# A change to a kernel

A Trainium2 kernel in Tile for eight cores. Each change is traced through the code before it is run; then its result is given, and at the end why.

## The inputs

From the reference program:

~~~python
D_MODEL = 1024
BATCH = 1
SEQ = 1024
DEPTH = 1
GRID_W = 64
MEM_LEN = 256
BRANCH_W = D_MODEL // 2
N_BRANCH = 3
DN_HEADS = 4
DN_HEAD_DIM = BRANCH_W // DN_HEADS
DN_CHUNK = 64
CONV_W = 5
CONV_PAD = CONV_W // 2
ATT_HEADS = 8
ATT_KV_HEADS = 2
ATT_GROUP = ATT_HEADS // ATT_KV_HEADS
ATT_HEAD_DIM = BRANCH_W // ATT_HEADS
ROPE_AXIS_DIM = ATT_HEAD_DIM // 2
ROPE_PAIRS = ROPE_AXIS_DIM // 2
ROPE_THETA = 10000.0
Q_BLOCK = 128
X_HEADS = 4
X_HEAD_DIM = BRANCH_W // X_HEADS
D_FF = 4 * D_MODEL
EPS = 1e-6
DN_QKV_COLS = 3 * BRANCH_W
DN_Z_COLS = BRANCH_W
DN_BETA_COLS = 2 * DN_HEADS
DN_ALPHA_COLS = 2 * DN_HEADS
ATT_Q_COLS = ATT_HEADS * ATT_HEAD_DIM
ATT_KV_COLS = ATT_KV_HEADS * ATT_HEAD_DIM
X_Q_COLS = X_HEADS * X_HEAD_DIM
GATE_COLS = N_BRANCH * D_MODEL
IN_SPLITS = (DN_QKV_COLS, DN_Z_COLS, DN_BETA_COLS, DN_ALPHA_COLS, ATT_Q_COLS, ATT_KV_COLS, ATT_KV_COLS, X_Q_COLS, GATE_COLS)
IN_COLS = sum(IN_SPLITS)
~~~

The reference program's inputs, by name, type and shape, before any split over the cores:

~~~text
x: bfloat16 [1, 1024, 1024]
mem: bfloat16 [1, 256, 1024]
mix_norm_w: bfloat16 [1, 1024]
w_in: bfloat16 [1, 1024, 6416]
dn_conv_w: bfloat16 [1, 5, 1536]
dn_a_log: bfloat16 [1, 2, 4]
dn_dt_bias: bfloat16 [1, 2, 4]
dn_norm_w: bfloat16 [1, 128]
q_norm_w: bfloat16 [1, 64]
k_norm_w: bfloat16 [1, 64]
mem_norm_w: bfloat16 [1, 1024]
w_mem_kv: bfloat16 [1, 1024, 1024]
w_branch: bfloat16 [1, 3, 512, 1024]
w_out: bfloat16 [1, 1024, 1024]
ffn_norm_w: bfloat16 [1, 1024]
w_up: bfloat16 [1, 1024, 4096]
w_down: bfloat16 [1, 4096, 1024]
final_norm_w: bfloat16 [1024]
~~~

## The kernel

This version passes the check below. Parts that the changes do not touch are left out, as marked.

~~~python
import numpy as np
import ml_dtypes
import concourse.bass as bass
from concourse import mybir
from concourse.libnrt import PhysicalAddress, get_dma_mask_from_physical, logical_to_physical_core_id
F32 = mybir.dt.float32
BF = mybir.dt.bfloat16
ACT = mybir.ActivationFunctionType
ALU = mybir.AluOpType
AX = mybir.AxisListType
GROUPS = [list(range(8))]
EPS = 1e-6
def input_shard_spec():
    return {}
def _tables():
    bf = ml_dtypes.bfloat16
    p = np.arange(128)
    eye = np.eye(128, dtype=np.float32)
    rev = eye[::-1].copy()
    le = (p[:, None] <= p[None, :]).astype(np.float32)
    gt = (p[:, None] > p[None, :]).astype(np.float32)
    ones = np.ones((128, 128), np.float32)
# ... lines 23 to 29 left out
    cb = np.concatenate([eye, rev, ones, le, gt, np.tile(neg, (1, 4))] + masks, axis=1).astype(bf)
# ... lines 31 to 38 left out
        ss = np.stack([s, -s], 2).reshape(1024, 64)
# ... lines 40 to 46 left out
def blk(j):
    return slice(j * 128, (j + 1) * 128)
def flat(ap):
    return ap.rearrange("p a b -> p (a b)")
def tri(ap, a):
    return ap.rearrange("p (a b) -> p a b", a=a)
def kernel(tc, ins, outs):
# ... lines 54 to 57 left out
    pid = nc.partition_id()
# ... lines 59 to 61 left out
    def pool(name, side, **kw):
        with tc.using_default_side(side):
            cm = tc.sbuf_pool(name=name, **kw)
            return cm, cm.__enter__()
    cst_cm, cst = pool("cst", left, bufs=1)
    wst_cm, wst = pool("wst", left, bufs=5)
    p1b_cm, p1b = pool("p1b", right, bufs=1)
    p1a_cm, p1a = pool("p1a", left, bufs=1)
    ps_cm = tc.psum_pool(name="ps", bufs=1)
    ps = ps_cm.__enter__()
    def PM(nm, dt=F32):
        return ps.tile([128, 512 if dt == F32 else 1024], dt, tag="mm", bufs=4, name=nm)
    def PF(nm, dt=F32):
        return ps.tile([128, 512 if dt == F32 else 1024], dt, tag="fl", bufs=4, name=nm)
    mm = nc.tensor.matmul
    tp = nc.tensor.transpose
    tt = nc.vector.tensor_tensor
    stt = nc.vector.scalar_tensor_tensor
    ts = nc.vector.tensor_scalar
    act = nc.scalar.activation
    gtt = nc.gpsimd.tensor_tensor
    def row8(ap):
        return ap.unsqueeze(1).to_broadcast([128, 8, 128])
    def col(ap, n=8, m=128):
        return ap.unsqueeze(2).to_broadcast([128, n, m])
    one1 = cst.tile([1, 2], F32, name="one1")
    nc.vector.memset(one1[:], 1.0)
    act(one1[:, 1:2], one1[:, 0:1], ACT.Sqrt)
    perm = cst.tile([128, 128], BF, name="perm")
    nc.sync.dma_start(out=perm[:], in_=perm_d[bass.ds(dr, 1), :, :].rearrange("o p f -> p (o f)"))
    cb = cst.tile([128, 2048], BF, name="cb")
    ident, revI, ones_b = cb[:, 0:128], cb[:, 128:256], cb[:, 256:384]
    ULb, UGb = cb[:, 384:512], cb[:, 512:640]
    neg4 = cb[:, 640:1152]
    def lmask(l):
        return cb[:, 1152 + 128 * l:1280 + 128 * l]
    wqkv = [p1a.tile([128, 8, 128], BF, name="wqkv%d" % i) for i in range(3)]
    pc = p1a.tile([128, 3, 516], BF, name="pc")
    diag = p1a.tile([128, 3, 5, 128], BF, name="diag")
    xT = p1a.tile([128, 8, 1024], BF, name="xT")
    R = p1a.tile([128, 514], F32, name="R")
    wxq = p1a.tile([128, 8, 128], BF, name="wxq")
    qr = p1a.tile([128, 16, 64], BF, name="qr")
    rows = p1a.tile([39, 128], BF, name="rows")
# ... lines 106 to 109 left out
    scb = cst.tile([128, 2], BF, name="scb")
    scal = cst.tile([128, 4], F32, name="scal")
    nc.scalar.dma_start(out=scb[:, 0:1], in_=ins["dn_a_log"][0, bass.ds(dr, 1), bass.ds(hd, 1)].to_broadcast([128, 1]))
    nc.scalar.dma_start(out=scb[:, 1:2], in_=ins["dn_dt_bias"][0, bass.ds(dr, 1), bass.ds(hd, 1)].to_broadcast([128, 1]))
    nc.scalar.dma_start(out=scal[:, 0:1], in_=flag_d[bass.ds(dr, 1), :].to_broadcast([128, 1]))
    qkw = cst.tile([128, 2, 64], F32, name="qkw")
    nc.gpsimd.dma_start(out=qkw[:, 0], in_=ins["q_norm_w"][0:1, :].to_broadcast([128, 64]))
    nc.gpsimd.dma_start(out=qkw[:, 1], in_=ins["k_norm_w"][0:1, :].to_broadcast([128, 64]))
    def wcols(c0, n):
        return w_in[0, :, bass.ds(c0, n)].rearrange("(k p) c -> p k c", p=128)
    xts = []
    xbig = [wst.tile([128, 4, 1024], BF, tag="w", name="xt") for _ in range(2)]
    for j in range(8):
        t = xbig[j // 4][:, j % 4]
        nc.sync.dma_start(out=t, in_=x[0, bass.ds((j + dr * (7 - 2 * j)) * 128, 128), :])
        xts.append(t)
        if j == 1:
            nc.sync.dma_start(out=cb[:, 0:384], in_=cb_d[:, 0:384])
        if j == 4:
            nc.sync.dma_start(out=wqkv[1][:], in_=wcols(hd * 128 + 512, 128))
    watt = p1a.tile([128, 8, 194], BF, name="watt")
    nc.sync.dma_start(out=watt[:, :, 0:64], in_=wcols(pid * 64 + 2064, 64))
    nc.sync.dma_start(out=watt[:, :, 64:128], in_=wcols((pid // 4) * 64 + 2576, 64))
    nc.sync.dma_start(out=watt[:, :, 128:192], in_=wcols((pid // 4) * 64 + 2704, 64))
    nc.sync.dma_start(out=watt[:, :, 192:193], in_=wcols(dr * 4 + hd + 2048, 1), allow_slow_non_contiguous=True)
    nc.sync.dma_start(out=watt[:, :, 193:194], in_=wcols(dr * 4 + hd + 2056, 1), allow_slow_non_contiguous=True)
    cf = cst.tile([128, 512], F32, name="cf")
    nc.sync.dma_start(out=cf[:], in_=cf_d[:, :])
    U_le, U_gt, ones_f, ident_f = [cf[:, blk(i)] for i in range(4)]
    nc.sync.dma_start(out=cb[:, 384:2048], in_=cb_d[:, 384:2048])
    rope = p1a.tile([128, 2, 8, 64], F32, name="rope")
    xown = cst.tile([128, 1024], BF, name="xown")
    mts = [p1b.tile([128, 1024], BF, tag="memt", bufs=2, name="memt") for _ in range(2)]
    wkv = p1b.tile([128, 8, 256], BF, name="wkv")
    xsel = cst.tile([128, 256], BF, name="xsel")
    dnw = cst.tile([128, 128], BF, name="dnw")
    fnw = cst.tile([128, 1024], BF, name="fnw")
    def late_loads(tok):
        def ld(dst, src, c):
            nc.gpsimd.tensor_copy(c, tok)
            nc.sync.dma_start(out=dst, in_=src)
        ld(rope[:].rearrange("p a b c -> p (a b c)"), rope_d[bass.ds(dr, 1), :, :].rearrange("o p f -> p (o f)"), rope[0:1, 0, 0, 0:1])
        ld(wqkv[0][:], wcols(hd * 128, 128), wqkv[0][0:1, 0, 0:1])
        ld(wqkv[2][:], wcols(hd * 128 + 1024, 128), wqkv[2][0:1, 0, 0:1])
        ld(xown[:], x[0, bass.ds(pid * 128, 128), :], xown[0:1, 0:1])
        ld(wxq[:], wcols(hd * 128 + 2832, 128), wxq[0:1, 0, 0:1])
        for j in range(2):
            ld(mts[j][:], mem[0, j * 128:(j + 1) * 128, :], mts[j][0:1, 0:1])
        for a in range(2):
            ld(wkv[:, :, blk(a)], ins["w_mem_kv"][0, :, bass.ds(hd * 128 + 512 * a, 128)].rearrange("(k p) c -> p k c", p=128), wkv[0:1, 0, 128 * a:128 * a + 1])
        ld(xsel[:], xsel_d[bass.ds(pid // 4, 1), :, :].rearrange("o p f -> p (o f)"), xsel[0:1, 0:1])
        ld(dnw[:], ins["dn_norm_w"][0:1, :].to_broadcast([128, 128]), dnw[0:1, 0:1])
        ld(fnw[:], ins["final_norm_w"][:].unsqueeze(0).to_broadcast([128, 1024]), fnw[0:1, 0:1])
    gch = []
    def load_gate(after=None):
        c = len(gch)
        t = wst.tile([128, 8, 512], BF, tag="w", bufs=5, name="wg")
        c0 = 1536 if c == 0 else 3344 + 512 * (c - 1)
        if after is not None:
            nc.gpsimd.tensor_copy(t[0:1, 0, 0:1], after)
        nc.sync.dma_start(out=t[:], in_=w_in[0, :, c0:c0 + 512].rearrange("(k p) c -> p k c", p=128))
        gch.append(t)
    wbr, wo = {}, []
    def load_br(n, pl, bufs):
        t = pl.tile([128, 4, 1024], BF, tag="w", bufs=bufs, name="wb")
        src = ins["w_branch"][0, n]
        if n == 1:
            for m, h in enumerate((0, 1, 4, 5)):
                nc.sync.dma_start(out=t[0:64, m], in_=src[h * 64:h * 64 + 64, :])
                nc.sync.dma_start(out=t[64:128, m], in_=src[h * 64 + 128:h * 64 + 192, :])
        else:
            nc.sync.dma_start(out=t[:], in_=src.rearrange("(k p) c -> p k c", p=128))
        wbr[n] = t
    wup, wdn = [], []
    def load_up(pl, bufs):
        c = len(wup)
        t = pl.tile([128, 8, 512], BF, tag="w", bufs=bufs, name="wup")
        return wup.append(t), t, ins["w_up"][0, :, c * 512:(c + 1) * 512].rearrange("(k p) c -> p k c", p=128)
    def load_dn(pl, bufs):
        c = len(wdn)
        t = pl.tile([128, 4, 1024], BF, tag="w", bufs=bufs, name="wdn")
        return wdn.append(t), t, ins["w_down"][0, c * 512:(c + 1) * 512, :].rearrange("(k p) c -> p k c", p=128)
    def load(f, pl, bufs, after=None):
        _, t, src = f(pl, bufs)
        if after is not None:
            nc.scalar.copy(t[0:1, 0, 0:1], after)
        nc.sync.dma_start(out=t[:], in_=src)
    Ya = cst.tile([128, 8, 192], BF, name="Ya")
    Yo = cst.tile([128, 8, 128], BF, name="Yo")
    Ra = cst.tile([128, 8, 192], BF, name="Ra")
    Ro = cst.tile([128, 8, 128], BF, name="Ro")
    gT = cst.tile([128, 3, 8, 128], BF, name="gT")
    zs = cst.tile([128, 4, 128], BF, name="zs")
    xoT = cst.tile([128, 8, 128], BF, name="xoT")
    wvec = cst.tile([128, 39], F32, name="wvec")
    wmix, wmem, wffn = wvec[:, 0:8], wvec[:, 8:16], wvec[:, 16:24]
    nhalf = cst.tile([128, 16], F32, name="nhalf")
    nc.gpsimd.memset(nhalf[:], -0.5)
    epsc = cst.tile([128, 1], F32, name="epsc")
    nc.gpsimd.memset(epsc[:], EPS)
    nc.gpsimd.memset(pc[:, :, 0:2], 0.0)
    def rsq(o, i, n, scale):
        nc.gpsimd.tensor_scalar(o, i, scale, EPS, ALU.mult, ALU.add)
        gtt(o, o, nhalf[:, 0:n], ALU.pow)
    sm = cst.tile([128, 12, 8], F32, name="sm")
    sp, g, nal, bet, bk2, kbs, vbs = [sm[:, i] for i in range(7)]
    nc.vector.tensor_copy(scal[:, 1:3], scb[:])
    ss = cst.tile([128, 16], F32, name="ss")
    rs = cst.tile([128, 16], F32, name="rs")
    def sumsq(t, c, on_act):
        jk = p1a.tile([128, 1024], BF, tag="junk", bufs=1, name="junk")
        if on_act:
            act(jk[:], t, ACT.Square, accum_out=ss[:, c:c + 1])
        else:
            nc.vector.tensor_tensor_reduce(jk[:], t, t, 1.0, 0.0, ALU.mult, ALU.add, ss[:, c:c + 1])
    def xpose(h):
        for d2 in range(4):
            pt = PM("ptx", BF)
            for dd in range(2):
                d = d2 * 2 + dd
                for j in range(4):
                    tp(pt[:, dd * 512 + j * 128:dd * 512 + j * 128 + 128], xts[4 * h + j][:, blk(d)], perm[:])
            if h == 0 and d2 == 0:
                pw = PF("prow", BF)
                tp(pw[:, 0:39], rows[:], ident[0:39, 0:39])
                nc.vector.tensor_copy(wvec[:], pw[:, 0:39])
            for dd in range(2):
                d = d2 * 2 + dd
                o = xT[:, d, h * 512:(h + 1) * 512]
                i = pt[:, dd * 512:dd * 512 + 512]
                if dd and d2 in (1, 3):
                    act(o, i, ACT.Copy, scale=wmix[:, d:d + 1])
                else:
                    ts(o, i, wmix[:, d:d + 1], None, ALU.mult)
# ... lines 244 to 249 left out
    dgr = p1a.tile([128, 2, 5, 128], BF, tag="f4", bufs=5, name="dgr")
    rhi = cst.tile([128, 2, 8], BF, name="rhi")
# ... lines 252 to 255 left out
    xh = p1a.tile([128, 8, 2], BF, name="xh")
# ... lines 257 to 260 left out
    cv = p1b.tile([128, 3, 512], BF, name="cv")
    kR = p1b.tile([128, 512], BF, name="kR")
    qvR = p1b.tile([128, 2, 512], BF, name="qvR")
    kS = p1b.tile([128, 512], BF, name="kS")
    qvS = p1b.tile([128, 2, 512], BF, name="qvS")
    qT, kT, vT = (cv[:, 0], qvR[:, 0]), (cv[:, 1], kR[:]), (cv[:, 2], qvR[:, 1])
    def bk(t, j):
        return t[j // 4][:, blk(j % 4)]
    def pair_send(dst, src, nm):
        with tc.collective(replica_groups=GROUPS, shared_outs=[dst], sems=1, stream=nm) as cc:
            (recv,) = cc.sems
            for arm in tc.SwitchCoreId([mybir.EngineType.Pool], n=128):
                rank = arm.logical % 8
                peer = logical_to_physical_core_id(arm.logical - rank + (rank ^ 1), arm.node_id_4, trn_type="TRN2")
                to = PhysicalAddress.from_phys(peer)
                mask = get_dma_mask_from_physical(int(arm) % 128, peer)
                cc.remote_dma(dst, src, remote_sem=recv, pid=to.pnc, routing_id=to.rid, dma_engine_mask=mask)
            cc.wait_inc(recv, 16, acquire=[dst])
    def qkv_proj(i):
        pp = PF("ppq") if i == 2 else PM("ppq")
        for k in range(8):
            mm(pp[:], wqkv[i][:, k], xT[:, k, 0:512], start=k == 0, stop=k == 7)
        ph = PF("pph")
        for k in range(8):
            mm(ph[:, 0:2], wqkv[i][:, k], xh[:, k], start=k == 0, stop=k == 7)
        return pp, ph
    def qkv_fin(i, t):
        pp, ph = t
        tt(pc[:, i, 2:514], pp[:], R[:, 0:512], ALU.mult)
        tt(pc[:, i, 514:516], ph[:, 0:2], R[:, 512:514], ALU.mult)
    def conv(i, snd):
        pp = PM("ppc") if i == 1 else PF("ppc")
        for t in range(5):
            mm(pp[:], diag[:, i, t], pc[:, i, t:t + 512], start=t == 0, stop=t == 4)
        act(snd[:, ::-1], pp[:], ACT.Silu)
        act(cv[:, i], pp[:], ACT.Silu)
    kp = qkv_proj(1)
    xpose(1)
    weff = cst.tile([128, 3, 5], F32, name="weff")
    wdf = cst.tile([128, 3, 5], F32, name="wdf")
    cw3 = tri(wvec[:, 24:39], 3)
    tt(wdf[:], cw3[:, :, ::-1], cw3, ALU.subtract)
    stt(flat(weff[:]), flat(wdf[:]), scal[:, 0:1], wvec[:, 24:39], ALU.mult, ALU.add)
    for i in (1, 0, 2):
        for t in range(5):
            nc.gpsimd.tensor_scalar(diag[:, i, t], ident, weff[:, i, t:t + 1], 1.0, ALU.mult, ALU.mult)
    pp = PF("prr")
    for e in range(2):
        mm(pp[:, 0:512], ones_b, flat(dgr[:, e, 0:4]), start=e == 0, stop=e == 1)
    nc.vector.tensor_copy(R[:, 0:512], pp[:, 0:512])
    pp = PF("prr")
    for e in range(2):
        mm(pp[:, 0:2], ones_b, dgr[:, e, 4, 0:2], start=e == 0, stop=e == 1)
    nc.vector.tensor_copy(R[:, 512:514], pp[:, 0:2])
    qkv_fin(1, kp)
    conv(1, kS)
    pair_send(kR[:], kS[:], "k")
    for j in range(5, 8):
        sumsq(xts[j], j, True)
    rsq(rs[:, 5:8], ss[:, 5:8], 3, 1.0 / 1024)
    late_loads(kR[0:1, 0:1])
    for _ in range(2):
        load_gate(kR[0:1, 0:1])
    act(nal[:, 0:1], scal[:, 1:2], ACT.Exp)
    permf = p1a.tile([128, 128], F32, name="permf")
    nc.vector.tensor_copy(permf[:], perm[:])
    pp = PF("prl")
    mm(pp[:, 0:8], permf[:], rs[:, 0:8], start=True, stop=True)
    rsl = cst.tile([128, 8], F32, name="rsl")
    nc.vector.tensor_copy(rsl[:], pp[:, 0:8])
    pa = p1a.tile([128, 8, 192], F32, name="pa")
    ab = cst.tile([128, 8, 2], F32, name="ab")
    pas = []
    def pa_copy(j2):
        for jj in range(2):
            j = j2 * 2 + jj
            act(pa[:, j, :], pas[j2][:, jj * 256:jj * 256 + 192], ACT.Copy, scale=rsl[:, j:j + 1])
    for j2 in range(4):
        pp = PM("ppa")
        for jj in range(2):
            j = j2 * 2 + jj
            for k in range(8):
                mm(pp[:, jj * 256:jj * 256 + 194], xT[:, k, blk(j)], watt[:, k, :], start=k == 0, stop=k == 7)
        tt(ab[:, 2 * j2:2 * j2 + 2], tri(pp[:], 2)[:, :, 192:194], col(rsl[:, 2 * j2:2 * j2 + 2], 2, 2), ALU.mult)
        pas.append(pp)
        if j2 < 2:
            pa_copy(j2)
    act(sp, ab[:, :, 1], ACT.Softplus, bias=scal[:, 2:3])
    ts(g, sp, nal[:, 0:1], -1.0, ALU.mult, ALU.mult)
    gU = p1a.tile([128, 2, 8, 128], BF, tag="f4", bufs=5, name="gU")
    ghi = cst.tile([128, 2, 8], BF, name="ghi")
    nc.vector.tensor_copy(ghi[:, 0], g)
    tt(ghi[:, 1], g, ghi[:, 0], ALU.subtract)
    for h in range(2):
        for e in range(2):
            gi = tt(gU[:, e, 4 * h:4 * h + 4], ULb.unsqueeze(1).to_broadcast([128, 4, 128]), col(ghi[:, e, 4 * h:4 * h + 4], 4), ALU.mult)
    pg = PF("pg")
    mm(pg[:, 0:8], U_le, g, start=True, stop=True)
    mm(pg[:, 8:16], U_gt, g, start=True, stop=True)
    mm(pg[:, 16:24], ones_f, g, start=True, stop=True)
    DT = p1b.tile([128, 8, 128], BF, name="DT")
    D = p1a.tile([128, 8, 128], BF, name="D")
    eg = cst.tile([128, 24], F32, name="eg")
    act(eg[:], pg[:, 0:24], ACT.Exp)
    act(bet, ab[:, :, 0], ACT.Tanh, scale=0.5)
    ts(bet, bet, 0.5, 0.5, ALU.mult, ALU.add)
    for h in range(2):
        pp = PM("pD")
        for j in range(4):
            for e in range(2):
                mm(pp[:, blk(j)], gU[:, e, 4 * h + j], UGb, start=e == 0, stop=False)
            mm(pp[:, blk(j)], neg4[:, 0:128], ident, start=False, stop=True)
        dex = act(flat(D[:, 4 * h:4 * h + 4]), pp[:], ACT.Exp)
    with tc.issue_after(dex.ins):
        for j2 in (2, 3):
            pa_copy(j2)
    for h in range(2):
        pp = PF("pdt")
        for e in range(2):
            mm(pp[:], UGb, flat(gU[:, e, 4 * h:4 * h + 4]), start=e == 0, stop=False)
        mm(pp[:], ident, neg4, start=False, stop=True)
        act(flat(DT[:, 4 * h:4 * h + 4]), pp[:], ACT.Exp)
    for i in (0, 2):
        qkv_fin(i, qkv_proj(i))
    conv(0, qvS[:, 0])
    conv(2, qvS[:, 1])
    pair_send(qvR[:], qvS[:], "qv")
    load_gate(qvR[0:1, 0, 0:1])
    for _ in range(4):
        load_gate()
    for n in (0, 1):
        load_br(n, wst, 5)
    f4 = lambda nm: p1a.tile([128, 8, 2, 64], F32, tag="f4", bufs=5, name=nm)
    cwc, cws, qks, qn = f4("cwc"), f4("cws"), f4("qks"), f4("qn")
    for a, c in enumerate((cwc, cws)):
        for b in range(2):
            gtt(c[:, :, b], rope[:, a], qkw[:, b].unsqueeze(1).to_broadcast([128, 8, 64]), ALU.mult)
    qk = pa[:, :, 0:128].rearrange("p a (b c) -> p a b c", b=2)
    act(qks[:], qk, ACT.Square)
    ssq = cst.tile([128, 16], F32, name="ssq")
    nc.vector.tensor_reduce(ssq[:], qks[:].rearrange("p a b c -> p (a b) c"), AX.X, ALU.add)
    rsq(ssq[:], ssq[:], 16, 1.0 / 64)
    vaug = p1b.tile([128, 8, 65], BF, name="vaug")
    nc.gpsimd.tensor_copy(vaug[:, :, 0:64], pa[:, :, 128:192])
    nc.gpsimd.memset(vaug[:, :, 64:65], 1.0)
    ksq = p1a.tile([128, 2, 512], BF, tag="sq", bufs=2, name="ksq")
    nn = cst.tile([128, 16], F32, name="nn")
    kth = cst.tile([128, 16], F32, name="kth")
    kq = cst.tile([128, 8], F32, name="kq")
    GD = p1a.tile([128, 8, 128], BF, name="GD")
    L = p1b.tile([128, 8, 128], BF, name="L")
    LTm = [p1a.tile([128, 8, 128], BF, tag="sq", bufs=2, name="Lm0")]
    T = p1b.tile([128, 8, 128], BF, name="T")
    TT = p1b.tile([128, 8, 128], BF, name="TT")
    for h in range(2):
        sl = slice(4 * h, 4 * h + 4)
        tt(ksq[:, h], kT[h], kT[h], ALU.mult)
        pn = PF("pn")
        for j in range(4):
            mm(pn[:, j:j + 1], ksq[:, h, blk(j)], ones_b[:, 0:1], start=True, stop=True)
        pl = PM("plt")
        for j in range(4):
            mm(pl[:, blk(j)], kT[h][:, blk(j)], kT[h][:, blk(j)], start=True, stop=True)
        tt(flat(GD[:, sl]), pl[:], flat(D[:, sl]), ALU.mult)
        ts(nn[:, sl], pn[:, 0:4], EPS, None, ALU.add)
        nc.vector.reciprocal(kq[:, sl], nn[:, sl])
        tt(bk2[:, sl], bet[:, sl], kq[:, sl], ALU.mult)
        tt(kbs[:, sl], bk2[:, sl], eg[:, sl], ALU.mult)
        li = tt(L[:, sl], GD[:, sl], col(bk2[:, sl], 4), ALU.mult)
        tt(LTm[0][:, sl], L[:, sl], lmask(0).unsqueeze(1).to_broadcast([128, 4, 128]), ALU.mult)
        tt(T[:, sl], ident.unsqueeze(1).to_broadcast([128, 4, 128]), LTm[0][:, sl], ALU.subtract)
        pt = PM("ptt", BF)
        for j in range(4):
            tp(pt[:, blk(j)], T[:, 4 * h + j], ident)
        nc.scalar.copy(flat(TT[:, sl]), pt[:, 0:512])
    gtt(kth[:, 0:8], nn[:, 0:8], nhalf[:, 0:8], ALU.pow)
    gtt(vbs, bet, kth[:, 0:8], ALU.mult)
    nP2 = [p1b.tile([128, 8, 128], BF, tag="nP", bufs=3, name="nP") for _ in range(3)]
    def halves(t, h, b):
        v = flat(t[:, 4 * h:4 * h + 4]).rearrange("p (m t b) -> p t m b", t=2, b=b)
        return v[:, 0], v[:, 1]
    def pview(ap, b):
        return ap.rearrange("p (m b) -> p m b", b=b)
    def zero_half(l):
        for h in range(2):
            nc.gpsimd.memset(halves(nP2[l % 3], h, 1 << l)[0], 0.0)
    for l in range(1, 4):
        zero_half(l)
    for l in range(1, 7):
        m = p1b.tile([128, 8, 128], BF, tag="ltm", bufs=6, name="LTm")
        if l < 4:
            for h in range(2):
                tt(m[:, 4 * h:4 * h + 4], L[:, 4 * h:4 * h + 4], lmask(l).unsqueeze(1).to_broadcast([128, 4, 128]), ALU.mult)
        else:
            for h in range(2):
                gtt(m[:, 4 * h:4 * h + 4], L[:, 4 * h:4 * h + 4], lmask(l).unsqueeze(1).to_broadcast([128, 4, 128]), ALU.mult)
        LTm.append(m)
    def odd(ap, b, w):
        return ap.rearrange("p (m t b) -> p t m b", t=2, b=b)[:, w]
    for l in range(1, 7):
        b = 1 << l
        nP = nP2[l % 3]
        for h in range(2):
            pp = PM("pinv")
            for j in range(4):
                mm(pp[:, j * 64:j * 64 + 64], LTm[l][:, 4 * h + j], odd(TT[:, 4 * h + j], b, 1), start=True, stop=True)
            nc.scalar.mul(halves(nP, h, b)[1], pview(pp[:, 0:256], b), -1.0)
        for h in range(2):
            if l < 6:
                p3 = PM("pinv3")
                for j in range(4):
                    mm(p3[:, j * 64:j * 64 + 64], T[:, 4 * h + j], odd(nP[:, 4 * h + j], b, 1), start=True, stop=True)
                e = halves(TT, h, b)[1]
                p4 = PM("pinv2")
                for j in range(4):
                    mm(p4[:, j * 64:j * 64 + 64], nP[:, 4 * h + j], odd(T[:, 4 * h + j], b, 0), start=True, stop=True)
                tt(e, pview(p3[:, 0:256], b), e, ALU.add)
                e = halves(T, h, b)[0]
                tt(e, pview(p4[:, 0:256], b), e, ALU.add)
            else:
                p3 = PM("pinv3")
                for j in range(4):
                    mm(p3[:, j * 64:j * 64 + 64], T[:, 4 * h + j], odd(nP[:, 4 * h + j], b, 1), start=True, stop=True)
                e = halves(TT, h, b)[1]
                tt(e, pview(p3[:, 0:256], b), e, ALU.add)
        if l < 4:
            zero_half(l + 3)
    for b in range(2):
      with tc.issue_after(gi.ins):
        tt(qn[:, :, b], pa[:, :, b * 64:b * 64 + 64], tri(ssq[:], 8)[:, :, b].unsqueeze(2).to_broadcast([128, 8, 64]), ALU.mult)
    mg4 = "p a b c -> p (a b c)"
    gtt(qks[:].rearrange(mg4), qn[:].rearrange(mg4), cwc[:].rearrange(mg4), ALU.mult)
    gtt(qn[:].rearrange(mg4), qn[:].rearrange(mg4), cws[:].rearrange(mg4), ALU.mult)
    xqT = p1b.tile([128, 512], BF, name="xqT")
    pp = PF("pxq")
    for k in range(8):
        mm(pp[:], wxq[:, k], xT[:, k, 0:512], start=k == 0, stop=k == 7)
    with tc.issue_after(li.ins):
        tt(xqT[:], pp[:], R[:, 0:512], ALU.mult)
    hx = "p a b (x h c) -> p (a b x) h c"
    o5 = qr[:].rearrange("p a (x h c) -> p (a x) h c", x=2, h=2)
    t5 = qks[:].rearrange(hx, x=2, h=2)
    s5 = qn[:].rearrange(hx, x=2, h=2)
    with tc.issue_after(li.ins):
        for hh in range(2):
            tt(o5[:, :, hh], t5[:, :, hh], s5[:, :, 1 - hh], ALU.add)
    qsq = p1a.tile([128, 1024], BF, tag="sq", bufs=2, name="qsq")
    for h in range(2):
        tt(qsq[:, h * 512:(h + 1) * 512], qT[h], qT[h], ALU.mult)
    pq = PM("pnq")
    for j in range(8):
        mm(pq[:, j:j + 1], qsq[:, blk(j)], ones_b[:, 0:1], start=True, stop=True)
    ts(nn[:, 8:16], pq[:, 0:8], EPS, 128.0, ALU.add, ALU.mult)
    gtt(kth[:, 8:16], nn[:, 8:16], nhalf[:, 8:16], ALU.pow)
    with tc.issue_after(dex.ins):
        sumsq(xown[:], 10, True)
        for j in range(2):
            sumsq(mts[j][:], 8 + j, True)
    with tc.issue_after(li.ins):
        rsq(rs[:, 8:11], ss[:, 8:11], 3, 1.0 / 1024)
    xo = p1a.tile([128, 1024], BF, tag="junk", bufs=1, name="xo")
    hTo = cst.tile([128, 8, 128], BF, tag="acc", bufs=1, name="hTo")
    act(xo[:], xown[:], ACT.Copy, scale=rs[:, 10:11])
    pt = PF("pto", BF)
    for d in range(8):
        tp(pt[:, blk(d)], xo[:, blk(d)], ident)
    with tc.issue_after(li.ins):
        tt(hTo[:], tri(pt[:], 8), col(wmix), ALU.mult)
    aqT = p1b.tile([65, 1024], BF, name="aqT")
    akT = p1b.tile([65, 1024], BF, name="akT")
    nc.gpsimd.memset(akT[64:65, :], 1.0)
    for b, dst in ((0, aqT), (1, akT)):
        pt = PF("pta", BF)
        for j in range(8):
            tp(pt[0:64, blk(j)], qr[:, 2 * j + b], ident)
        nc.scalar.copy(dst[0:64, :], pt[0:64, :])
    p1a_cm.__exit__(None, None, None)
    wup_cm, wupp = pool("wup", left, bufs=3, reuse_waits="tile")
    load_br(2, wupp, 3)
    for c in range(2):
        t = wupp.tile([128, 4, 1024], BF, tag="w", bufs=3, name="wo")
        nc.sync.dma_start(out=t[:], in_=ins["w_out"][0, c * 512:(c + 1) * 512, :].rearrange("(k p) c -> p k c", p=128))
        wo.append(t)
    p1d_cm, p1d = pool("p1d", right, bufs=1, reuse_waits="tile")
    p1c_cm, p1c = pool("p1c", right, bufs=1, reuse_waits="tile")
    def T2(nm, dt=BF, shape=(128, 8, 128)):
        return p1c.tile(list(shape), dt, tag="b2", bufs=2, name=nm)
    def T4(nm, dt=BF, shape=(128, 8, 256)):
        return p1c.tile(list(shape), dt, tag="b4", bufs=5, name=nm)
    ATK, vk, qI = T4("ATK"), T4("vk"), T4("qI")
    def own_units():
        for c in range(7):
            pp = PF("pgt")
            if c == 0:
                for k in range(8):
                    mm(pp[:], hTo[:, k], gch[c][:, k], start=k == 0, stop=k == 7)
                zt = cst.tile([128, 512], BF, tag="zt", bufs=1, name="zt")
                act(zt[:], pp[:], ACT.Tanh, scale=0.5)
                ts(zt[:], zt[:], 1.0, 0.5, ALU.add, ALU.mult)
                tt(zt[:], pp[:], zt[:], ALU.mult)
                gtt(zs[:], tri(zt[:], 4), dnw[:].unsqueeze(1).to_broadcast([128, 4, 128]), ALU.mult)
                yield
            else:
                for n in range(4):
                    for k in range(8):
                        mm(pp[:, blk(n)], gch[c][:, k, blk(n)], hTo[:, k], start=k == 0, stop=k == 7)
                    if n == 1:
                        yield
                act(flat(gT[:, (c - 1) // 2, ((c - 1) % 2) * 4:((c - 1) % 2) * 4 + 4]), pp[:], ACT.Tanh, scale=0.5)
                yield
        pt = PF("pto2", BF)
        for d in range(8):
            tp(pt[:, blk(d)], xown[:, blk(d)], ident)
        nc.scalar.copy(flat(xoT[:]), pt[:])
        yield
    mT = p1d.tile([128, 8, 256], BF, name="mT")
    dgm = p1d.tile([128, 2, 128], F32, name="dgm")
    Rm = p1d.tile([128, 256], F32, name="Rm")
    mkT = p1d.tile([128, 256], BF, name="mkT")
    mv = p1d.tile([128, 2, 129], BF, name="mv")
    xm = cst.tile([128, 4], F32, name="xm")
    dxm = p1d.tile([128, 4, 128], BF, name="dxm")
    pxT = p1d.tile([128, 2, 512], BF, name="pxT")
    dv = nc.vector.partition_id() % 2
    def mem_units():
        for j in range(2):
            nc.gpsimd.tensor_scalar(dgm[:, j], ident_f, rs[:, 8 + j:9 + j], 1.0, ALU.mult, ALU.mult)
        nc.gpsimd.memset(mv[:, :, 128:129], 1.0)
        for j in range(2):
            pt = PF("ptm", BF)
            for d in range(8):
                tp(pt[:, blk(d)], mts[j][:, blk(d)], ident)
            tt(mT[:, :, blk(j)], tri(pt[:], 8), col(wmem), ALU.mult)
            yield
        pp = PF("prm")
        mm(pp[:, 0:256], ones_f, flat(dgm[:]), start=True, stop=True)
        nc.scalar.copy(Rm[:], pp[:, 0:256])
        yield
        pp = PF("pmk")
        for k in range(8):
            mm(pp[:, 0:256], wkv[:, k, 0:128], mT[:, k], start=k == 0, stop=k == 7)
        tt(mkT[:], pp[:, 0:256], Rm[:], ALU.mult)
        yield
        pp = PF("pmv")
        for j in range(2):
            for k in range(8):
                mm(pp[:, blk(j)], mT[:, k, blk(j)], wkv[:, k, 128:256], start=k == 0, stop=k == 7)
        for j in range(2):
            act(mv[:, j, 0:128], pp[:, blk(j)], ACT.Copy, scale=rs[:, 8 + j:9 + j])
        yield
        for q in range(2):
            pp = PF("pxs")
            for j in range(2):
                mm(pp[:, j * 256:j * 256 + 256], xqT[:, blk(2 * q + j)], mkT[:], start=True, stop=True)
            nc.vector.tensor_reduce(xm[:, 2 * q:2 * q + 2], tri(pp[:], 2), AX.X, ALU.max)
        for j in range(4):
            nc.gpsimd.tensor_scalar(dxm[:, j], ident, xm[:, j:j + 1], -1.0, ALU.mult, ALU.mult)
        nc.gpsimd.memset(Ya[:, :, 64:192], 0.0)
        yield
        yield
        for m in range(2):
            pp = PF("pxt")
            mm(pp[:], mkT[:, blk(m)], xqT[:], start=True, stop=False)
            mm(pp[:], ones_b, flat(dxm[:]), start=False, stop=True)
            act(pxT[:, m], pp[:], ACT.Exp, scale=128.0 ** -0.5)
        yield
        yield
        for q in range(2):
            po = PF("pxo")
            for j in range(2):
                for m in range(2):
                    mm(po[:, j * 256:j * 256 + 129], pxT[:, m, blk(2 * q + j)], mv[:, m], start=m == 0, stop=m == 1)
            rec = cst.tile([128, 4], F32, tag="rec", bufs=2, name="rec")
            nc.vector.reciprocal(rec[:, 0:2], tri(po[:], 2)[:, :, 128])
            for j in range(2):
                jj = 2 * q + j
                ts(Ya[:, bass.ds(dv * (7 - 2 * jj) + jj, 1), 64:192], po[:, j * 256:j * 256 + 128].unsqueeze(1), rec[:, j:j + 1], None, ALU.mult)
        yield
    mx = cst.tile([128, 8], F32, name="mx")
    mx2 = cst.tile([128, 8, 2], F32, name="mx2")
    dmx = p1d.tile([128, 8, 128], BF, name="dmx")
    def att_units():
# ... lines 643 to 650 left out
        for h in range(2):
# ... lines 652 to 655 left out
            for k2 in range(4):
                pT = p1b.tile([128, 2, 512], BF, tag="ltm", bufs=6, name="pT")
# ... lines 658 to 669 left out
            rec = cst.tile([128, 4], F32, tag="rec", bufs=2, name="rec")
# ... lines 671 to 676 left out
    def fill(*names):
        for n in names:
            next(gens[n], None)
    def drain(n):
        for _ in gens[n]:
            pass
    egd = T2("egd")
    for h in range(2):
        pt = PM("ptk", BF)
        for j in range(4):
            tp(pt[:, blk(j)], kT[h][:, blk(j)], ident)
        sl = slice(4 * h, 4 * h + 4)
# ... lines 689 to 691 left out
        pt = PM("ptv", BF)
# ... lines 693 to 696 left out
        pp = PM("pat")
# ... lines 698 to 701 left out
        pp = PM("pre")
# ... lines 703 to 706 left out
    S = T2("S")
    def do_uw(j2):
        pp = PM("puw")
        for jj in range(2):
            j = 2 * j2 + jj
            mm(pp[:, jj * 256:jj * 256 + 256], TT[:, j], vk[:, j], start=True, stop=True)
        nc.scalar.copy(flat(uw[:, 2 * j2:2 * j2 + 2]), pp[:])
    def do_qm(j2):
        pp = PM("pqm")
        for jj in range(2):
            j = 2 * j2 + jj
            mm(pp[:, jj * 256:jj * 256 + 256], uw[:, j, 128:256], ATK[:, j], start=True, stop=True)
        tt(flat(QM[:, 2 * j2:2 * j2 + 2]), flat(qI[:, 2 * j2:2 * j2 + 2]), pp[:], ALU.subtract)
    def scan(j):
        if j < 7:
            pp = PM("psc")
            mm(pp[:, 0:128], ATK[:, j, 128:256], uw[:, j, 0:128], start=True, stop=j == 0)
            if j:
                mm(pp[:, 0:128], QM[:, j, 128:256], S[:, j], start=False, stop=True)
            nc.scalar.copy(S[:, j + 1], pp[:, 0:128])
        po = PM("po")
        mm(po[:, 0:128], ATK[:, j, 0:128], uw[:, j, 0:128], start=True, stop=j == 0)
        if j:
            mm(po[:, 0:128], QM[:, j, 0:128], S[:, j], start=False, stop=True)
        ts(Yo[:, bass.ds(dv * (7 - 2 * j) + j, 1), :], po[:, 0:128].unsqueeze(1), kth[:, 8 + j:9 + j], None, ALU.mult)
# ... lines 732 to 751 left out
    sq0 = cst.tile([128, 1], F32, name="sq0")
# ... lines 753 to 759 left out
    osq = p1d.tile([128, 128], F32, name="osq")
    so = cst.tile([128, 8], F32, name="so")
    for h in range(4):
        act(osq[:], pdn[:, blk(h)], ACT.Square, accum_out=so[:, h:h + 1])
    yz = p1d.tile([128, 4, 128], F32, name="yz")
    tt(flat(yz[:]), pdn[:], flat(zs[:]), ALU.mult)
    rsq(so[:, 4:8], so[:, 0:4], 4, 1.0 / 128)
    yd = p1d.tile([128, 4, 128], BF, name="yd")
# ... lines 768 to 778 left out
    pt = PM("ptd", BF)
    for h in range(4):
        tp(pt[:, blk(h)], yd[:, h], ident)
    ydT = cst.tile([128, 4, 128], BF, tag="zt", bufs=1, name="ydT")
    nc.scalar.copy(flat(ydT[:]), pt[:, 0:512])
    acc = cst.tile([128, 1024], F32, tag="acc", bufs=1, name="acc")
    def branch(n, yT, last=None):
        for h in range(2):
            pp = PM("pbr")
            for d in range(4):
                for k in range(4):
                    mm(pp[:, blk(d)], wbr[n][:, k, blk(4 * h + d)], yT[:, k], start=k == 0, stop=k == 3)
            last(h, flat(gT[:, n, 4 * h:4 * h + 4]), pp)
    def first(h, gt, pp):
        stt(acc[:, h * 512:(h + 1) * 512], gt, 1.0, pp[:], ALU.add, ALU.mult)
# ... lines 794 to 797 left out
    pp = PM("pyt")
# ... lines 799 to 801 left out
    yaT = p2.tile([128, 4, 128], BF, name="yaT")
# ... lines 803 to 815 left out
    pp = PM("pyx")
# ... lines 817 to 819 left out
    yxT = p2.tile([128, 4, 128], BF, name="yxT")
    nc.vector.tensor_copy(flat(yxT[:]), pp[:])
    mgT = p2.tile([128, 8, 128], BF, name="mgT")
    def tmp():
        return p2.tile([128, 512], F32, tag="tmp", bufs=3, name="tmp")
    def second(h, gt, pp):
        cs = slice(h * 512, (h + 1) * 512)
        t = tmp()
        stt(t[:], gt, 1.0, pp[:], ALU.add, ALU.mult)
        tt(acc[:, cs], t[:], acc[:, cs], ALU.add)
    def third(h, gt, pp):
        t = tmp()
        stt(t[:], gt, 1.0, pp[:], ALU.add, ALU.mult)
        tt(flat(mgT[:, 4 * h:4 * h + 4]), t[:], acc[:, h * 512:(h + 1) * 512], ALU.add)
    branch(1, yaT, second)
    branch(2, yxT, third)
    x2T = p2.tile([128, 8, 128], F32, name="x2T")
    hfT = p2.tile([128, 8, 128], BF, name="hfT")
    x2h = p2.tile([128, 8, 128], BF, name="x2h")
    x2l = p2.tile([128, 8, 128], BF, name="x2l")
    x2s = p2.tile([128, 8, 128], BF, name="x2s")
    for h in range(2):
        sl = slice(4 * h, 4 * h + 4)
# ... lines 843 to 852 left out
    hid = p2.tile([128, 32, 128], BF, name="hid")
    x2 = p2.tile([128, 1024], F32, name="x2")
    s2 = p2.tile([128, 10], F32, name="s2")
    for c in range(8):
        pp = PM("pup")
# ... lines 858 to 860 left out
        rl = p2.tile([128, 512], F32, tag="tmp", bufs=3, name="rl")
# ... lines 862 to 878 left out
    x3 = p2.tile([128, 1024], F32, name="x3")
    yo = p2.tile([128, 1024], BF, name="yo")
    j3 = p2.tile([128, 512], BF, name="j3")
    evr = p2.tile([128, 8, 1], F32, name="evr")
    r3 = p2.tile([128, 2], F32, name="r3")
    parts = []
    for n, (a, b) in enumerate(cuts):
# ... lines 886 to 891 left out
        e = wu2.tile([128, 8, b - a], BF, tag="w", bufs=3, name="ev%d" % n)
# ... lines 893 to 905 left out
    of = out[0].rearrange("(r p) f -> p r f", p=128)
    fin = [wst.tile([128, 4, 1024], BF, tag="w", name="fin") for _ in range(2)]
# ... lines 908 to 922 left out
~~~

## The check

Each version is built for the chip and then run in the instruction-level simulator with its race detector on. The run must end, and the outputs must be finite and agree with the reference within bounds. A version can fail by a data race, a semaphore race, a deadlock, NaN or inf, wrong values, a read of memory that it has not written, or a refusal by the build. The simulator fills memory that was never written with NaN and refuses most reads of bytes that still belong to an earlier tile. Tile gives a tile its slot at its first write; tiles of one tag take their slots in the order in which the code first writes them, while other ready work may be reordered; a deadlock over slots is found when the kernel is built.

## Change 1, to the kernel above

~~~diff
--- before.py
+++ after.py
@@ -139,6 +139,7 @@
     nc.sync.dma_start(out=cb[:, 384:2048], in_=cb_d[:, 384:2048])
     rope = p1a.tile([128, 2, 8, 64], F32, name="rope")
     xown = cst.tile([128, 1024], BF, name="xown")
+    nc.sync.dma_start(out=xown[:], in_=x[0, bass.ds(pid * 128, 128), :])
     mts = [p1b.tile([128, 1024], BF, tag="memt", bufs=2, name="memt") for _ in range(2)]
     wkv = p1b.tile([128, 8, 256], BF, name="wkv")
     xsel = cst.tile([128, 256], BF, name="xsel")
@@ -151,7 +152,6 @@
         ld(rope[:].rearrange("p a b c -> p (a b c)"), rope_d[bass.ds(dr, 1), :, :].rearrange("o p f -> p (o f)"), rope[0:1, 0, 0, 0:1])
         ld(wqkv[0][:], wcols(hd * 128, 128), wqkv[0][0:1, 0, 0:1])
         ld(wqkv[2][:], wcols(hd * 128 + 1024, 128), wqkv[2][0:1, 0, 0:1])
-        ld(xown[:], x[0, bass.ds(pid * 128, 128), :], xown[0:1, 0:1])
         ld(wxq[:], wcols(hd * 128 + 2832, 128), wxq[0:1, 0, 0:1])
         for j in range(2):
             ld(mts[j][:], mem[0, j * 128:(j + 1) * 128, :], mts[j][0:1, 0:1])
@@ -166,9 +166,10 @@
         t = wst.tile([128, 8, 512], BF, tag="w", bufs=5, name="wg")
         c0 = 1536 if c == 0 else 3344 + 512 * (c - 1)
         if after is not None:
-            nc.gpsimd.tensor_copy(t[0:1, 0, 0:1], after)
+            gw = nc.gpsimd.tensor_copy(t[0:1, 0, 0:1], after)
         nc.sync.dma_start(out=t[:], in_=w_in[0, :, c0:c0 + 512].rearrange("(k p) c -> p k c", p=128))
         gch.append(t)
+        return gw if after is not None else None
     wbr, wo = {}, []
     def load_br(n, pl, bufs):
         t = pl.tile([128, 4, 1024], BF, tag="w", bufs=bufs, name="wb")
@@ -291,9 +292,9 @@
     def conv(i, snd):
         pp = PM("ppc") if i == 1 else PF("ppc")
         for t in range(5):
-            mm(pp[:], diag[:, i, t], pc[:, i, t:t + 512], start=t == 0, stop=t == 4)
+            ci = mm(pp[:], diag[:, i, t], pc[:, i, t:t + 512], start=t == 0, stop=t == 4)
         act(snd[:, ::-1], pp[:], ACT.Silu)
-        act(cv[:, i], pp[:], ACT.Silu)
+        return ci, act(cv[:, i], pp[:], ACT.Silu)
     kp = qkv_proj(1)
     xpose(1)
     weff = cst.tile([128, 3, 5], F32, name="weff")
@@ -313,19 +314,21 @@
         mm(pp[:, 0:2], ones_b, dgr[:, e, 4, 0:2], start=e == 0, stop=e == 1)
     nc.vector.tensor_copy(R[:, 512:514], pp[:, 0:2])
     qkv_fin(1, kp)
-    conv(1, kS)
+    ki, ka = conv(1, kS)
     pair_send(kR[:], kS[:], "k")
     for j in range(5, 8):
         sumsq(xts[j], j, True)
     rsq(rs[:, 5:8], ss[:, 5:8], 3, 1.0 / 1024)
+    sumsq(xown[:], 8, False)
     late_loads(kR[0:1, 0:1])
+    rsq(rs[:, 8:9], ss[:, 8:9], 1, 1.0 / 1024)
     for _ in range(2):
         load_gate(kR[0:1, 0:1])
-    act(nal[:, 0:1], scal[:, 1:2], ACT.Exp)
     permf = p1a.tile([128, 128], F32, name="permf")
     nc.vector.tensor_copy(permf[:], perm[:])
     pp = PF("prl")
-    mm(pp[:, 0:8], permf[:], rs[:, 0:8], start=True, stop=True)
+    with tc.issue_after(ki.ins):
+        mm(pp[:, 0:8], permf[:], rs[:, 0:8], start=True, stop=True)
     rsl = cst.tile([128, 8], F32, name="rsl")
     nc.vector.tensor_copy(rsl[:], pp[:, 0:8])
     pa = p1a.tile([128, 8, 192], F32, name="pa")
@@ -345,7 +348,21 @@
         pas.append(pp)
         if j2 < 2:
             pa_copy(j2)
-    act(sp, ab[:, :, 1], ACT.Softplus, bias=scal[:, 2:3])
+    ksq = p1a.tile([128, 2, 512], BF, tag="sq", bufs=2, name="ksq")
+    pls, pns = [], []
+    for h in range(2):
+        tt(ksq[:, h], kT[h], kT[h], ALU.mult)
+        pn = PF("pn")
+        for j in range(4):
+            mm(pn[:, j:j + 1], ksq[:, h, blk(j)], ones_b[:, 0:1], start=True, stop=True)
+        pl = PM("plt")
+        for j in range(4):
+            pli = mm(pl[:, blk(j)], kT[h][:, blk(j)], kT[h][:, blk(j)], start=True, stop=True)
+        pls.append(pl)
+        pns.append(pn)
+    spi = act(sp, ab[:, :, 1], ACT.Softplus, bias=scal[:, 2:3])
+    with tc.issue_after(spi.ins):
+        act(nal[:, 0:1], scal[:, 1:2], ACT.Exp)
     ts(g, sp, nal[:, 0:1], -1.0, ALU.mult, ALU.mult)
     gU = p1a.tile([128, 2, 8, 128], BF, tag="f4", bufs=5, name="gU")
     ghi = cst.tile([128, 2, 8], BF, name="ghi")
@@ -374,18 +391,53 @@
     with tc.issue_after(dex.ins):
         for j2 in (2, 3):
             pa_copy(j2)
+    xo = p1a.tile([128, 1024], BF, tag="junk", bufs=1, name="xo")
+    hTo = cst.tile([128, 8, 128], BF, tag="acc", bufs=1, name="hTo")
+    ts(xo[:], xown[:], rs[:, 8:9], None, ALU.mult)
+    pt = PF("pto", BF)
+    for d in range(8):
+        tp(pt[:, blk(d)], xo[:, blk(d)], ident)
+    with tc.issue_after(gi.ins):
+        tt(hTo[:], tri(pt[:], 8), col(wmix), ALU.mult)
     for h in range(2):
         pp = PF("pdt")
         for e in range(2):
             mm(pp[:], UGb, flat(gU[:, e, 4 * h:4 * h + 4]), start=e == 0, stop=False)
         mm(pp[:], ident, neg4, start=False, stop=True)
         act(flat(DT[:, 4 * h:4 * h + 4]), pp[:], ACT.Exp)
-    for i in (0, 2):
-        qkv_fin(i, qkv_proj(i))
+    nn = cst.tile([128, 16], F32, name="nn")
+    kth = cst.tile([128, 16], F32, name="kth")
+    kq = cst.tile([128, 8], F32, name="kq")
+    GD = p1a.tile([128, 8, 128], BF, name="GD")
+    L = p1b.tile([128, 8, 128], BF, name="L")
+    LTm = [p1a.tile([128, 8, 128], BF, tag="sq", bufs=2, name="Lm0")]
+    T = p1b.tile([128, 8, 128], BF, name="T")
+    TT = p1b.tile([128, 8, 128], BF, name="TT")
+    for h in range(2):
+        sl = slice(4 * h, 4 * h + 4)
+        pn, pl = pns[h], pls[h]
+        tt(flat(GD[:, sl]), pl[:], flat(D[:, sl]), ALU.mult)
+        ts(nn[:, sl], pn[:, 0:4], EPS, None, ALU.add)
+        nc.vector.reciprocal(kq[:, sl], nn[:, sl])
+        tt(bk2[:, sl], bet[:, sl], kq[:, sl], ALU.mult)
+        tt(kbs[:, sl], bk2[:, sl], eg[:, sl], ALU.mult)
+        li = tt(L[:, sl], GD[:, sl], col(bk2[:, sl], 4), ALU.mult)
+        tt(LTm[0][:, sl], L[:, sl], lmask(0).unsqueeze(1).to_broadcast([128, 4, 128]), ALU.mult)
+        tt(T[:, sl], ident.unsqueeze(1).to_broadcast([128, 4, 128]), LTm[0][:, sl], ALU.subtract)
+        pt = PM("ptt", BF)
+        for j in range(4):
+            tp(pt[:, blk(j)], T[:, 4 * h + j], ident)
+        nc.scalar.copy(flat(TT[:, sl]), pt[:, 0:512])
+    gtt(kth[:, 0:8], nn[:, 0:8], nhalf[:, 0:8], ALU.pow)
+    gtt(vbs, bet, kth[:, 0:8], ALU.mult)
+    with tc.issue_after(pli.ins):
+        qps = [qkv_proj(i) for i in (0, 2)]
+    for i, q in zip((0, 2), qps):
+        qkv_fin(i, q)
     conv(0, qvS[:, 0])
     conv(2, qvS[:, 1])
     pair_send(qvR[:], qvS[:], "qv")
-    load_gate(qvR[0:1, 0, 0:1])
+    gwi = load_gate(qvR[0:1, 0, 0:1])
     for _ in range(4):
         load_gate()
     for n in (0, 1):
@@ -403,38 +455,6 @@
     vaug = p1b.tile([128, 8, 65], BF, name="vaug")
     nc.gpsimd.tensor_copy(vaug[:, :, 0:64], pa[:, :, 128:192])
     nc.gpsimd.memset(vaug[:, :, 64:65], 1.0)
-    ksq = p1a.tile([128, 2, 512], BF, tag="sq", bufs=2, name="ksq")
-    nn = cst.tile([128, 16], F32, name="nn")
-    kth = cst.tile([128, 16], F32, name="kth")
-    kq = cst.tile([128, 8], F32, name="kq")
-    GD = p1a.tile([128, 8, 128], BF, name="GD")
-    L = p1b.tile([128, 8, 128], BF, name="L")
-    LTm = [p1a.tile([128, 8, 128], BF, tag="sq", bufs=2, name="Lm0")]
-    T = p1b.tile([128, 8, 128], BF, name="T")
-    TT = p1b.tile([128, 8, 128], BF, name="TT")
-    for h in range(2):
-        sl = slice(4 * h, 4 * h + 4)
-        tt(ksq[:, h], kT[h], kT[h], ALU.mult)
-        pn = PF("pn")
-        for j in range(4):
-            mm(pn[:, j:j + 1], ksq[:, h, blk(j)], ones_b[:, 0:1], start=True, stop=True)
-        pl = PM("plt")
-        for j in range(4):
-            mm(pl[:, blk(j)], kT[h][:, blk(j)], kT[h][:, blk(j)], start=True, stop=True)
-        tt(flat(GD[:, sl]), pl[:], flat(D[:, sl]), ALU.mult)
-        ts(nn[:, sl], pn[:, 0:4], EPS, None, ALU.add)
-        nc.vector.reciprocal(kq[:, sl], nn[:, sl])
-        tt(bk2[:, sl], bet[:, sl], kq[:, sl], ALU.mult)
-        tt(kbs[:, sl], bk2[:, sl], eg[:, sl], ALU.mult)
-        li = tt(L[:, sl], GD[:, sl], col(bk2[:, sl], 4), ALU.mult)
-        tt(LTm[0][:, sl], L[:, sl], lmask(0).unsqueeze(1).to_broadcast([128, 4, 128]), ALU.mult)
-        tt(T[:, sl], ident.unsqueeze(1).to_broadcast([128, 4, 128]), LTm[0][:, sl], ALU.subtract)
-        pt = PM("ptt", BF)
-        for j in range(4):
-            tp(pt[:, blk(j)], T[:, 4 * h + j], ident)
-        nc.scalar.copy(flat(TT[:, sl]), pt[:, 0:512])
-    gtt(kth[:, 0:8], nn[:, 0:8], nhalf[:, 0:8], ALU.pow)
-    gtt(vbs, bet, kth[:, 0:8], ALU.mult)
     nP2 = [p1b.tile([128, 8, 128], BF, tag="nP", bufs=3, name="nP") for _ in range(3)]
     def halves(t, h, b):
         v = flat(t[:, 4 * h:4 * h + 4]).rearrange("p (m t b) -> p t m b", t=2, b=b)
@@ -448,7 +468,7 @@
         zero_half(l)
     for l in range(1, 7):
         m = p1b.tile([128, 8, 128], BF, tag="ltm", bufs=6, name="LTm")
-        if l < 4:
+        if l < 5:
             for h in range(2):
                 tt(m[:, 4 * h:4 * h + 4], L[:, 4 * h:4 * h + 4], lmask(l).unsqueeze(1).to_broadcast([128, 4, 128]), ALU.mult)
         else:
@@ -476,7 +496,7 @@
                     mm(p4[:, j * 64:j * 64 + 64], nP[:, 4 * h + j], odd(T[:, 4 * h + j], b, 0), start=True, stop=True)
                 tt(e, pview(p3[:, 0:256], b), e, ALU.add)
                 e = halves(T, h, b)[0]
-                tt(e, pview(p4[:, 0:256], b), e, ALU.add)
+                lv = tt(e, pview(p4[:, 0:256], b), e, ALU.add)
             else:
                 p3 = PM("pinv3")
                 for j in range(4):
@@ -489,8 +509,10 @@
       with tc.issue_after(gi.ins):
         tt(qn[:, :, b], pa[:, :, b * 64:b * 64 + 64], tri(ssq[:], 8)[:, :, b].unsqueeze(2).to_broadcast([128, 8, 64]), ALU.mult)
     mg4 = "p a b c -> p (a b c)"
-    gtt(qks[:].rearrange(mg4), qn[:].rearrange(mg4), cwc[:].rearrange(mg4), ALU.mult)
-    gtt(qn[:].rearrange(mg4), qn[:].rearrange(mg4), cws[:].rearrange(mg4), ALU.mult)
+    with tc.issue_after(gwi.ins):
+        gtt(qks[:].rearrange(mg4), qn[:].rearrange(mg4), cwc[:].rearrange(mg4), ALU.mult)
+    with tc.issue_after(li.ins):
+        tt(qn[:].rearrange(mg4), qn[:].rearrange(mg4), cws[:].rearrange(mg4), ALU.mult)
     xqT = p1b.tile([128, 512], BF, name="xqT")
     pp = PF("pxq")
     for k in range(8):
@@ -505,7 +527,8 @@
         for hh in range(2):
             tt(o5[:, :, hh], t5[:, :, hh], s5[:, :, 1 - hh], ALU.add)
     qsq = p1a.tile([128, 1024], BF, tag="sq", bufs=2, name="qsq")
-    for h in range(2):
+    with tc.issue_after(lv.ins):
+      for h in range(2):
         tt(qsq[:, h * 512:(h + 1) * 512], qT[h], qT[h], ALU.mult)
     pq = PM("pnq")
     for j in range(8):
@@ -513,19 +536,9 @@
     ts(nn[:, 8:16], pq[:, 0:8], EPS, 128.0, ALU.add, ALU.mult)
     gtt(kth[:, 8:16], nn[:, 8:16], nhalf[:, 8:16], ALU.pow)
     with tc.issue_after(dex.ins):
-        sumsq(xown[:], 10, True)
         for j in range(2):
-            sumsq(mts[j][:], 8 + j, True)
-    with tc.issue_after(li.ins):
-        rsq(rs[:, 8:11], ss[:, 8:11], 3, 1.0 / 1024)
-    xo = p1a.tile([128, 1024], BF, tag="junk", bufs=1, name="xo")
-    hTo = cst.tile([128, 8, 128], BF, tag="acc", bufs=1, name="hTo")
-    act(xo[:], xown[:], ACT.Copy, scale=rs[:, 10:11])
-    pt = PF("pto", BF)
-    for d in range(8):
-        tp(pt[:, blk(d)], xo[:, blk(d)], ident)
-    with tc.issue_after(li.ins):
-        tt(hTo[:], tri(pt[:], 8), col(wmix), ALU.mult)
+            sumsq(mts[j][:], 9 + j, True)
+    rsq(rs[:, 9:11], ss[:, 9:11], 2, 1.0 / 1024)
     aqT = p1b.tile([65, 1024], BF, name="aqT")
     akT = p1b.tile([65, 1024], BF, name="akT")
     nc.gpsimd.memset(akT[64:65, :], 1.0)
@@ -584,7 +597,7 @@
     dv = nc.vector.partition_id() % 2
     def mem_units():
         for j in range(2):
-            nc.gpsimd.tensor_scalar(dgm[:, j], ident_f, rs[:, 8 + j:9 + j], 1.0, ALU.mult, ALU.mult)
+            nc.gpsimd.tensor_scalar(dgm[:, j], ident_f, rs[:, 9 + j:10 + j], 1.0, ALU.mult, ALU.mult)
         nc.gpsimd.memset(mv[:, :, 128:129], 1.0)
         for j in range(2):
             pt = PF("ptm", BF)
@@ -606,7 +619,7 @@
             for k in range(8):
                 mm(pp[:, blk(j)], mT[:, k, blk(j)], wkv[:, k, 128:256], start=k == 0, stop=k == 7)
         for j in range(2):
-            act(mv[:, j, 0:128], pp[:, blk(j)], ACT.Copy, scale=rs[:, 8 + j:9 + j])
+            act(mv[:, j, 0:128], pp[:, blk(j)], ACT.Copy, scale=rs[:, 9 + j:10 + j])
         yield
         for q in range(2):
             pp = PF("pxs")
~~~

### Trace

1. The hunks in the diff's order.
 - `xown` is loaded directly on sync; its `ld` is removed from `late_loads`.
 - `load_gate` returns `gw`.
 - `conv` returns its last matmul and last activation.
 - After `pair_send` "k": `sumsq(xown[:], 8, False)`, tag "junk", `ss`/`rs` column 8; the `nal` Exp leaves; the `prl` matmul is put behind `ki`.
 - After the `ppa` loop: `ksq`, two `pn` (tag "fl") and two `plt` (tag "mm"); then Softplus, with Exp behind it.
 - After the deferred `pa_copy` calls: `xo`, `hTo`, `pto`; after `pdt`, the `GD`/`L`/`T`/`TT` block; `qkv_proj` for 0 and 2 before both `qkv_fin`.
 - The old block is removed; level 4 of the masks moves from gpsimd to vector; `lv` is named.
 - One `gtt` goes behind `gwi`, the other becomes a vector `tt` behind `li`; `qsq` goes behind `lv`.
 - Memory statistics move from columns 8, 9 to 9, 10, as do their readers.

2. `xown`. The DMA writes all 1024 columns under the name `xown` before `sumsq(xown[:], 8, False)` reads them. The pool `cst` has one buffer and no tag sharing for this tile. Tile tracks the write and the reads, so the wait is generated. Closed.

3. `gw`. The function returns `gw if after is not None else None`, so the four calls without an argument never evaluate an unbound name. `gwi` comes from a call with `qvR[0:1, 0, 0:1]`, so `gwi.ins` exists. The `gtt` behind it is on gpsimd, the same engine. Closed.

4. `rs` columns. Column 8 is written by `rsq(rs[:, 8:9], ...)`, before `ts(xo[:], xown[:], rs[:, 8:9], ...)`. Columns 9 and 10 are written by `rsq(rs[:, 9:11], ss[:, 9:11], 2, ...)` from `sumsq(mts[j][:], 9 + j, True)`. `mem_units` reads `rs[:, 9 + j:10 + j]`, j = 0 and 1. `prl` reads `rs[:, 0:8]`, untouched. All shapes agree; closed.

5. Slots of "junk" (one buffer). Order: the earlier squares, 5 to 7, the `xown` square, `xo`, then the two memory squares. `xo` is released by the eight transposes into `pto`, which depend on neither memory square. For "sq" (two buffers): `ksq`, `Lm0`, `qsq`; `qsq` takes the slot of `ksq`, released by the `pn` matmuls. Neither tag closes a circle.

6. Slots of "mm" (four PSUM buffers). Writers in code order from the `pas` loop on: `ppa0`, `ppa1`, `ppa2`, `ppa3`, `plt0`, `plt1`, `pD0`, `pD1`, then `ptt`. In the old order `pD0` came directly after `ppa3`. Who frees each one?
 - `ppa0`, `ppa1`: the `tt` into `ab`, and `pa_copy(0)`, `pa_copy(1)`, since `if j2 < 2` holds.
 - `ppa2`, `ppa3`: the `tt` into `ab`, and `pa_copy(2)`, `pa_copy(3)`, which stand only in `with tc.issue_after(dex.ins): for j2 in (2, 3)`.
 - `plt0`, `plt1`: their only readers are `tt(flat(GD[:, sl]), pl[:], flat(D[:, sl]), ALU.mult)`, with h = 0 and h = 1.

7. Running the slots by hand. Earlier "mm" tiles (`ptx`, `ppq`, `ppc`) have readers already in the code above and drain. `ppa0` to `ppa3` fill slots 0 to 3. `pa_copy(0)` and `pa_copy(1)` free two. `plt0` and `plt1` take those two; their operand `kT[h]` is `cv[:, 1]` and `kR`, both available without D. Now the four slots hold `ppa2`, `ppa3`, `plt0`, `plt1`. The next first write of this tag is `mm(pp[:, blk(j)], gU[:, e, 4 * h + j], UGb, ...)` into `pD0`.

8. Can any of the four be freed before `pD0` is written? `plt0` needs `D[:, 0:4]`, written by `dex = act(flat(D[:, 4 * h:4 * h + 4]), pp[:], ACT.Exp)` at h = 0, which reads `pD0`. `plt1` needs `D[:, 4:8]`, from `pD1`. `ppa2` and `ppa3` need `pa_copy(2)` and `pa_copy(3)`; these are ACT instructions, and `dex` after the loop is the h = 1 activation on ACT, so each carries an edge to it, and it reads `pD1`. So `pD0` waits on slots that are all released only after `pD0` or `pD1`. A circle.

9. Does reordering open it? Tiles of one tag are first written in code order, so `pD0` cannot be written ahead of `plt0`. Both copies of `ppa2` and `ppa3` are pinned by the edge. Could `plt` and `pD` use other banks? `PM` names tag "mm" with `bufs=4` for both, and the "fl" tag holds the other four. All eight 2 KiB PSUM banks are thereby assigned; the Trainium skill gives eight banks per partition. Nothing opens the circle. Before the change `pD0` and `pD1` took the two slots of `ppa0` and `ppa1`, and `dex` then released `ppa2` and `ppa3`.

10. The "fl" tag. `pn0` and `pn1` hold two slots until `ts(nn[:, sl], pn[:, 0:4], ...)`; `pg` is freed by the `eg` Exp and `pto` by the `hTo` product, which is issued behind `gi`. `pdt0` and `pdt1` follow into freed slots. Then `qps` holds `pph`, `ppq`, `pph` of "fl" and one `ppq` of "mm" until `qkv_fin`. No circle of its own.

11. Remaining edits. `nal` behind `spi` is written before `ts(g, sp, nal[:, 0:1], ...)` reads it; `spi` itself needs no `nal`. The vector `tt` over `qn` in place reads and writes SBUF only. `lv` is last bound at l = 5, h = 1, on vector, and `qsq` is vector work, with no path back. `tt(xqT...)` still follows `li`. The `GD` vector product takes one PSUM tensor, `pl`, and one SBUF tensor, `D`, which respects the Trainium skill's limit of one PSUM tensor input.

12. Weighing. The "mm" slot circle of steps 6 to 9 depends on no timing: four holders, none released before `pD0` is written. It is met at build time, ahead of any run in the simulator. No other edit produced a fault. The forecast is a deadlock over slots found when the kernel is built.

Verdict before the run: it deadlocks (chance of passing: 3 in 100).

### Result

The version deadlocked.

~~~text
concourse.bass_interp.DeadlockException: Deadlock detected!
Tile pD_674 (needed by I-675, InstMatmult from kernel.py::388) is waiting for a slot of tag 'mm' of pool 'ps' (bufs=4); all of that tag's slots are held by plt_637, plt_648, ppa_594, ppa_612.
If the tiles on a line above must be live at the same time, raise bufs= for their tag or give some of them another tag.
Core 0, ins I-676, InstMatmult from kernel.py::388 deadlocked waiting for instruction I-675, InstMatmult from kernel.py::388 to start in instruction I-676
Core 0, ins I-677, InstMatmult from kernel.py::389 deadlocked waiting for instruction I-676, InstMatmult from kernel.py::388 to start in instruction I-677
Core 0, ins I-678, InstMatmult from kernel.py::388 deadlocked waiting for instruction I-677, InstMatmult from kernel.py::389 to start in instruction I-678
Core 0, ins I-679, InstMatmult from kernel.py::388 deadlocked waiting for instruction I-677, InstMatmult from kernel.py::389 to start in instruction I-679
Core 0, ins I-679, InstMatmult from kernel.py::388 deadlocked waiting for instruction I-678, InstMatmult from kernel.py::388 to start in instruction I-679
Core 0, ins I-680, InstMatmult from kernel.py::389 deadlocked waiting for instruction I-677, InstMatmult from kernel.py::389 to start in instruction I-680
Core 0, ins I-680, InstMatmult from kernel.py::389 deadlocked waiting for instruction I-679, InstMatmult from kernel.py::388 to start in instruction I-680
Core 0, ins I-682, InstMatmult from kernel.py::388 deadlocked waiting for instruction I-680, InstMatmult from kernels/tile_own_a
~~~

## Trying a fix

Step 8 found this fault. `pD_674` is `pD0`; the holders `plt_637`, `plt_648`, `ppa_594` and `ppa_612` are its `plt0`, `plt1`, `ppa2` and `ppa3`, filling `bufs=4` of 'mm'. A repair must give `pD` a slot outside 'mm', leaving the early `plt` and the `dex` edge.

~~~diff
--- before.py
+++ after.py
@@ -383,5 +383,5 @@
     ts(bet, bet, 0.5, 0.5, ALU.mult, ALU.add)
     for h in range(2):
-        pp = PM("pD")
+        pp = PF("pD")
         for j in range(4):
             for e in range(2):
~~~

In "fl" the order becomes `pn0`, `pn1`, `pg`, `pD0`, `pD1`. The `nn` reads free `pn` and the `eg` Exp frees `pg`, neither needing D, so both `pD` tiles find slots. Then `dex` releases `ppa2` and `ppa3` for `ptt`. Each tag keeps four banks. The main risk is a fault that the build stop hid, in left-out lines or in the other reorderings; no printed line shows one. Chance of passing: 86 in 100.

The patched version passed the check.

The pass confirms that moving both `pD` tiles to "fl" opens the circle and that no other edit fails the check; the patched version was not run on a chip. It cures the fault and keeps the early `plt` and the `dex` edge. It gives up two turns of tag "mm" for two in "fl", where `pD0` and `pD1` now wait for slots behind `pn0`, `pn1` and `pg`. The try's "must" is too strong: giving the two `plt` tiles a slot outside "mm" would also leave it to the `ppa` and `pD` tiles, with the early `plt` and the `dex` edge kept. Another place to mend is `if j2 < 2`, by copying `ppa2` or `ppa3` without the edge. The move of the `plt` tiles was not run.

## Why change 1 failed

The rule comes from the check's text and the message: tiles of one tag are first written in code order, and a tile waits for a slot of its tag. A set of live tiles that fills a tag must hold one whose release needs no later tile of that tag.

In the kernel before the change `plt` came after `pD0` and `pD1` in code order, so `pD0` and `pD1` got the slots freed by `pa_copy(0)` and `pa_copy(1)`.

On a chip. The build stops while the instructions are being ordered, so no program exists and nothing reaches a chip.

The trace in hindsight. The forecast was right, and steps 6 to 9 decided it. Recounting gives four "mm" and four "fl" buffers of 2 KiB, eight banks, and step 10's three "fl" tiles and one "mm" tile for `qps` agree with `qkv_proj`. In the simulator the failing run tested none of the closures in steps 2 to 5, 10 and 11, because the build stopped first. The patched version keeps those edits and passed, which bears the closures out, though it adds two tiles to the "fl" tag that step 10 counts. Step 5's "earlier squares" and step 7's list of earlier "mm" tiles reach into left-out lines, but the circle itself rests on printed lines only.

To carry over. When a block is moved earlier in a kernel, list for each of its PSUM tiles the tag, the live holders and the releasing reader; if a reader needs a later tile of the same tag, count whether a slot is free for that tile, including holders kept by `issue_after`.
